# A change to a kernel

A Trainium2 kernel in Tile for eight cores. Each change is traced through the code before it is run; then its result is given, and at the end why.

## The inputs

From the reference program:

~~~python
D_MODEL = 1024
BATCH = 1
SEQ = 512
DEPTH = 1
DEC_BATCH = 1
DEC_SEQ = 2048
PAST_LEN = 128
MIX_WIDTH = D_MODEL
FOURIER_WIDTH = D_MODEL // 2
N_FOURIER_GROUPS = 4
FOURIER_GROUP = FOURIER_WIDTH // N_FOURIER_GROUPS
HEAD_DIM = 64
N_HEADS = (MIX_WIDTH - FOURIER_WIDTH) // HEAD_DIM
N_KV_HEADS = 2
Q_PER_KV = N_HEADS // N_KV_HEADS
ATTN_WIDTH = N_HEADS * HEAD_DIM
KV_WIDTH = N_KV_HEADS * HEAD_DIM
IN_WIDTH = FOURIER_WIDTH + ATTN_WIDTH + 2 * KV_WIDTH
WINDOW = 128
BLOCK = 128
D_FF = 4 * D_MODEL
LN_EPS = 1e-5
DEEPNORM_ALPHA = (2.0 * DEPTH) ** 0.25
DEEPNORM_BETA = (8.0 * DEPTH) ** -0.25
NEG_BIG = -1e30
kernel_name = 'hymba_fnet_swa_alibi_deepnorm_encoder'
_drawn_inputs = setup_float32
def setup_float32(seed: int = 0) -> dict:
    key = jax.random.key(0)
    ks = jax.random.split(key, 16)
    f32 = jnp.float32
    nrm = lambda k, shape, s: jax.random.normal(k, shape, f32) * s
    return {
        'x_prompt': nrm(ks[0], (BATCH, SEQ, D_MODEL), 1.0),
        'x_sample': nrm(ks[1], (DEC_BATCH, DEC_SEQ, D_MODEL), 1.0),
        'ln_emb_g': 1.0 + nrm(ks[2], (D_MODEL,), 0.02),
        'ln_emb_b': nrm(ks[3], (D_MODEL,), 0.02),
        'w_in': nrm(ks[4], (DEPTH, D_MODEL, IN_WIDTH), D_MODEL ** -0.5),
        'w_fourier': nrm(ks[5], (DEPTH, N_FOURIER_GROUPS, FOURIER_GROUP, FOURIER_GROUP), FOURIER_GROUP ** -0.5),
        'sink_logits': nrm(ks[6], (DEPTH, N_HEADS), 0.5),
        'w_out': nrm(ks[7], (DEPTH, MIX_WIDTH, D_MODEL), DEEPNORM_BETA * MIX_WIDTH ** -0.5),
        'ln_mix_g': 1.0 + nrm(ks[8], (DEPTH, D_MODEL), 0.02),
        'ln_mix_b': nrm(ks[9], (DEPTH, D_MODEL), 0.02),
        'w_ff1': nrm(ks[10], (DEPTH, D_MODEL, D_FF), D_MODEL ** -0.5),
        'w_ff2': nrm(ks[11], (DEPTH, D_FF, D_MODEL), DEEPNORM_BETA * D_FF ** -0.5),
        'ln_ffn_g': 1.0 + nrm(ks[12], (DEPTH, D_MODEL), 0.02),
        'ln_ffn_b': nrm(ks[13], (DEPTH, D_MODEL), 0.02),
    }
def setup_float32(seed=0):
    import zlib
    import numpy as np
    out = dict(_drawn_inputs(seed))
    spreads = {}
    factors = {'ln_emb_b': 2.796,
     'sink_logits': 8.0,
     'ln_mix_g': 7.653,
     'ln_mix_b': 7.287,
     'ln_ffn_g': 8.284,
     'ln_ffn_b': 7.924}
    for name, (base, spread) in spreads.items():
        noise = np.random.default_rng([zlib.crc32(name.encode()), seed]).standard_normal(out[name].shape)
        drawn = base * np.exp(spread * noise) if base else spread * noise
        out[name] = __import__('jax').numpy.asarray(drawn.astype(out[name].dtype))
    for name, factor in factors.items():
        out[name] = (out[name] * factor).astype(out[name].dtype)
    return out
def setup_inputs():
    return {k: jnp.asarray(v).astype(jnp.bfloat16) for k, v in setup_float32(0).items()}
~~~

## The kernel

This version passes the check below.

~~~python
import ml_dtypes
import numpy as np
import concourse.bass as bass
import concourse.tile as tile
from concourse import mybir
from concourse.expressions import smax, smin
from concourse.libnrt import (
    PhysicalAddress,
    get_dma_mask_from_physical,
    logical_to_physical_core_id,
)
BF = mybir.dt.bfloat16
F32 = mybir.dt.float32
ALU = mybir.AluOpType
ACTF = mybir.ActivationFunctionType
AX = mybir.AxisListType
GROUPS = [list(range(8))]
ALPHA = 2.0 ** 0.25
EPS = 1e-5
MASK = -2.56e32
CORES = ("core_a", "core_b", "hbm")
def input_shard_spec():
    return {
        "x_sample": (None, CORES, None),
        "x_prompt": (None, CORES, None),
    }
def _tables():
    bf = ml_dtypes.bfloat16
    c = np.arange(128)
    ang = 2 * np.pi * np.outer(c, c) / 128
    C, S = np.cos(ang), np.sin(ang)
    chan = np.zeros((8, 128, 2, 2, 128))
    for r in range(8):
        a, b = r >> 2, (r >> 1) & 1
        phi = (-1.0) ** a * (1j ** b)
        chan[r, :, 0, 0], chan[r, :, 0, 1] = C, S
        chan[r, :, 1, 0] = phi.real * C - phi.imag * S
        chan[r, :, 1, 1] = phi.real * S + phi.imag * C
    seq = np.zeros((2, 128, 2, 2, 4, 512))
    seqp = np.zeros((2, 64, 2, 4, 256))
    for sh in range(2):
        for kk in range(2):
            s = 4 * np.arange(512) + 2 * kk + sh
            for j in range(4):
                th = 2 * np.pi * (np.outer(128 * j + np.arange(128), s) % 2048) / 2048
                seq[sh, :, kk, 0, j] = np.cos(th) / 512
                seq[sh, :, kk, 1, j] = -np.sin(th) / 512
        s = 2 * np.arange(256) + sh
        for j in range(4):
            th = 2 * np.pi * (np.outer(64 * j + np.arange(64), s) % 512) / 512 - (np.pi / 2) * (j >> 1) * sh
            seqp[sh, :, 0, j] = np.cos(th) / 256
            seqp[sh, :, 1, j] = -np.sin(th) / 256
    dist = np.zeros((8, 64, 5, 320))
    for r in range(8):
        for s in range(5):
            if s < 4:
                q = 256 * r + 64 * s + np.arange(64)
                k = 256 * r + 64 * (s - 2) + np.arange(320)
                n = 2048
            else:
                q = 64 * r + np.arange(64)
                k = 64 * min(max(r - 2, 0), 3) + np.arange(320)
                n = 512
            rel = np.abs(k[None, :] - q[:, None])
            ok = (rel <= 128) & (k >= 0)[None, :] & (k < n)[None, :]
            dist[r, :, s] = np.where(ok, -rel, MASK)
    diag = np.zeros((128, 384))
    diag[:, 0:128] = np.eye(128)
    isl = np.zeros((128, 4))
    for i in range(4):
        slope = np.repeat([2.0 ** -(i + 5), 2.0 ** -(i + 1)], 64)
        diag[:, 128 + 64 * i:192 + 64 * i] = slope[:, None] * np.tile(np.eye(64), (2, 1))
        isl[:, i] = 1.0 / slope
    tabs = [np.ascontiguousarray(t.astype(np.float32).astype(bf)) for t in
            (chan.reshape(8, 128, 512), seq.reshape(2, 128, 8192), seqp.reshape(2, 64, 2048),
             dist.reshape(8, 64, 1600), diag, isl)]
    i = np.arange(128)
    pair = np.concatenate([-1.0 / (128 // m) * (i[:, None] % m == i[None, :] % m) for m in (64, 32)], axis=1)
    pair2 = np.concatenate([-1.0 / 1024 * (i[:, None] % m == i[None, :] % m) for m in (64, 32)], axis=1)
    return tabs + [np.ascontiguousarray(t.astype(np.float32)) for t in (pair, pair2)]
def kernel(tc, ins, outs):
    nc = tc.nc
    chan_d, seq_d, seqp_d, dist_d, diag_d, isl_d, pair_d, pair2_d = [
        nc.inline_tensor(t, name=f"tab{i}") for i, t in enumerate(_tables())]
    pid_sp = nc.sync.partition_id()
    pid_v = nc.vector.partition_id()
    prev_v = nc.vector.snap(smax(pid_v, 1) - 1)
    next_v = nc.vector.snap(smin(pid_v + 1, 7))
    win_v = nc.vector.snap(smin(smax(pid_v, 2) - 2, 3))
    sh_sp = nc.sync.snap(pid_sp % 2)
    def load(out, in_):
        return nc.sync.dma_start(out=out, in_=in_)
    def bcast(v, n, p=128):
        return bass.AP(tensor=v.tensor, offset=v.offset, ap=[[0, p], [1, n]])
    xs, xp = ins["x_sample"][0], ins["x_prompt"][0]
    w_in, w_out, w_f = ins["w_in"][0], ins["w_out"][0], ins["w_fourier"][0]
    w_ff1, w_ff2 = ins["w_ff1"][0], ins["w_ff2"][0]
    def vec(name):
        v = ins[name]
        return v[:] if len(v.shape) == 1 else v[0]
    NT = [128, 128, 64]
    NC = [1024, 1024, 512]
    COL = [0, 192, 128]
    SLOT = [0, 1, 3, 4, 2]
    per = tc.alloc_tile_pool(name="per", bufs=1)
    small = tc.alloc_tile_pool(name="small", bufs=2)
    psum = tc.alloc_tile_pool(name="psum", bufs=1, space=bass.MemoryType.PSUM)
    def rtile(t):
        return small.tile([128, NC[t]], F32, name="r", tag="r" if t < 2 else "rp", bufs=2)
    def ps1(shape, dt, name):
        return psum.tile(shape, dt, name=name, tag="b1", bufs=8)
    x0 = [per.tile([128, NC[t]], BF, name=f"x0_{t}", tag=f"x0_{t}") for t in range(3)]
    x1 = [per.tile([128, NC[t]], BF, name=f"x1_{t}") for t in range(3)]
    def vec_tiles(nm, tag):
        return (per.tile([128, 2, 1024], BF, name=f"v{nm}", tag=f"v{tag}"),
                per.tile([128, 2, 512], BF, name=f"w{nm}", tag=f"w{tag}"))
    def load_vec(tiles, nm):
        for i, gb in enumerate("gb"):
            v = vec(f"ln_{nm}_{gb}")
            load(tiles[0][:, i, :], bcast(v, 1024))
            for c in range(2):
                load(tiles[1][64 * c:64 * c + 64, i, :], bcast(v[512 * c:512 * c + 512], 512, 64))
    vec_e = vec_tiles("e", "e")
    vec_m = vec_tiles("m", "m")
    diag = per.tile([128, 384], BF, name="diag")
    pair = per.tile([128, 2, 128], F32, name="pair")
    gbr = per.tile([32, 128], BF, name="gbr")
    gbT = per.tile([128, 32], F32, name="gbT")
    epst = per.tile([128, 1], F32, name="epst")
    x1T = per.tile([128, 8, 320], BF, name="x1T")
    wo = per.tile([128, 8, 1024], BF, name="wo", tag="wo")
    ff1 = [per.tile([128, 8, 1024], BF, name="ff10", tag="ff10")]
    order = tc.manual_schedule(engines={mybir.EngineType.PE, mybir.EngineType.Activation, mybir.EngineType.DVE,
                                        mybir.EngineType.SP, mybir.EngineType.Pool})
    order.__enter__()
    early = tc.alloc_tile_pool(name="early", bufs=1)
    def et(shape, name, dt=BF, tag=None, bufs=None):
        kw = {} if bufs is None else {"bufs": bufs}
        return early.tile(shape, dt, name=name, tag=tag or name, **kw)
    xin = et([128, 2560], "xin")
    x0T = et([128, 8, 320], "x0T")
    win = et([128, 8, 1280], "win")
    chan = et([128, 2, 2, 128], "chan")
    wf = et([128, 4, 128], "wf")
    seq = et([128, 2, 2, 4, 512], "seq")
    seqp = et([64, 2, 4, 256], "seqp")
    KX = et([128, 2, 5, 320], "KX")
    isl = et([128, 4], "isl")
    sinkb = et([128, 4], "sinkb")
    skc = et([128, 2, 4], "skc")
    warm = et([128, 512], "warm", tag="ha")
    qbd = et([128, 4, 5, 128], "qbd")
    VP = et([128, 3, 128], "VP")
    KV = et([128, 8, 704], "KV")
    X = et([128, 2, 8, 256], "X")
    XP = et([64, 8, 256], "XP")
    hf = et([128, 2, 8, 64], "hf")
    hfp = et([128, 8, 32], "hfp")
    cc_ctx = tc.collective(replica_groups=GROUPS, shared_outs=[KV[:], X[:], XP[:], hf[:], hfp[:]], sems=5)
    cc = cc_ctx.__enter__()
    nc.vector.memset(warm[:], 0.0)
    nc.vector.memset(epst[:], EPS)
    nc.gpsimd.memset(skc[:], 0.0)
    nc.gpsimd.memset(VP[64:128, 2, :], 0.0)
    dummy = small.tile([128, 1], F32, name="dummy")
    nc.scalar.activation(dummy[:], epst[:], ACTF.Sqrt)
    xv = [xin[:, 0:1024], xin[:, 1024:2048], xin[:, 2048:2560]]
    load(xv[0], xs[0:128, :])
    load(xv[1], xs[128:256, :])
    for c in range(2):
        load(xv[2][64 * c:64 * c + 64, :], xp[:, 512 * c:512 * c + 512])
    load(diag[:], diag_d[:, :])
    for i, nm in enumerate(["ln_emb_g", "ln_emb_b", "ln_mix_g", "ln_mix_b"]):
        load(gbr[8 * i:8 * i + 8, :], vec(nm).rearrange("(k p) -> k p", p=128))
    load(pair[:].rearrange("p a b -> p (a b)"), pair_d[:, :])
    wv = w_in.rearrange("(k p) f -> p k f", p=128)
    load(win[:, :, 1024:1280], wv[:, :, 1024:1280])
    load(chan[:].rearrange("p a b c -> p (a b c)"), chan_d[bass.ds(pid_sp, 1)].rearrange("o p f -> p (o f)"))
    load(wf[:], w_f.rearrange("g c d -> c g d"))
    load(win[:, :, 0:256], wv[:, :, 0:256])
    load(win[:, :, 256:512], wv[:, :, 256:512])
    load(isl[:], isl_d[:, :])
    for a in range(2):
        load(sinkb[64 - 64 * a:128 - 64 * a, :], bcast(ins["sink_logits"][0][4 * a:4 * a + 4], 4, 64))
    def warm_up(n):
        p = ps1([128, 512], F32, "pwarm")
        for _ in range(n):
            nc.tensor.matmul(p[:], warm[:, 0:128], warm[:], start=True, stop=True)
    slopes = diag[:, 128:384].rearrange("p (i q) -> p i q", i=4)
    for a in range(2):
        rr = slice(64 - 64 * a, 128 - 64 * a)
        nc.gpsimd.tensor_copy(qbd[rr, :, :, 64 * a:64 * a + 64],
                              slopes[rr].unsqueeze(2).to_broadcast([64, 4, 5, 64]))
    warm_up(12)
    def stats(src, ncol):
        nch = ncol // 512
        st = small.tile([128, nch, 6], F32, name="st", tag=f"st{nch}")
        for c in range(nch):
            nc.vector.bn_stats(st[:, c, :], src[:, 512 * c:512 * c + 512])
        return st
    def aggr(st):
        mv = small.tile([128, 2], F32, name="mv")
        nc.vector.bn_aggr(mv[:], st[:].rearrange("p a b -> p (a b)"))
        return mv
    def combine_a(mv):
        nc.vector.scalar_tensor_tensor(mv[:, 1:2], mv[:, 0:1], mv[:, 0:1], mv[:, 1:2], ALU.mult, ALU.add)
    def combine_mm(mv, which=0):
        pp = ps1([128, 2], F32, "pstat")
        nc.tensor.matmul(pp[:], pair[:, which, :], mv[:], start=True, stop=True)
        return pp
    def combine_b(pp):
        nm = small.tile([128, 2], F32, name="nm")
        nc.vector.tensor_copy(nm[:], pp[:])
        nv = small.tile([128, 1], F32, name="nv")
        nc.vector.scalar_tensor_tensor(nv[:], nm[:, 0:1], nm[:, 0:1], nm[:, 1:2], ALU.mult, ALU.add)
        return nm[:, 0:1], nv[:]
    def std(var, scale=1.0):
        rs = small.tile([128, 1], F32, name="rs", bufs=4)
        nc.scalar.activation(rs[:], var, ACTF.Sqrt, bias=epst[:], scale=scale)
        return rs
    def normalize(out, src, mu, rs, neg=False):
        nc.vector.reciprocal(rs[:], rs[:])
        nc.vector.tensor_scalar(out, src, mu, rs[:], ALU.add if neg else ALU.subtract, ALU.mult)
    def transposes(src, t):
        nb = NC[t] // 256
        tps = []
        for e in range(2):
            tp = ps1([128, nb, 128], BF, "tp")
            for b in range(nb):
                c0 = 128 * (nb * e + b)
                nc.tensor.transpose(tp[:, b, :], src[:, c0:c0 + 128], diag[:, 0:128])
            tps.append(tp)
        return tps
    def evac_part(tps, t, e, dst, base, engine, ks=(0, 1, 2, 3)):
        for k in ks:
            if t < 2:
                kk, i = 4 * e + k, tps[e][:, k, :]
            else:
                kk, i = 2 * e + k % 2 + 4 * (k // 2), tps[e][:, k % 2, 64 * (k // 2):64 * (k // 2) + 64]
            g, bb = gbT[:, base + kk:base + kk + 1], gbT[:, base + 8 + kk:base + 9 + kk]
            o = dst[:, kk, COL[t]:COL[t] + NT[t]]
            if engine == "d":
                nc.vector.tensor_scalar(o, i, g, bb, ALU.mult, ALU.add)
            else:
                nc.scalar.activation(o, i, ACTF.Identity, bias=bb, scale=g)
    def evac_scaled(tps, t, dst, base, engines="da"):
        for e in range(2):
            evac_part(tps, t, e, dst, base, engines[e])
    def affine_pool(x, t, vt):
        v = vt[0] if t < 2 else vt[1]
        nc.gpsimd.tensor_tensor(x[:], x[:], v[:, 0, :], ALU.mult)
        nc.gpsimd.tensor_tensor(x[:], x[:], v[:, 1, :], ALU.add)
    junk = small.tile([128, 1024], BF, name="junk", bufs=1)
    s1 = small.tile([128, 2], F32, name="s1")
    nc.scalar.activation(junk[:], xv[1], ACTF.Identity, scale=1.0 / 1024, accum_out=s1[:, 0:1])
    mv0 = aggr(stats(xv[0], 1024))
    stp = stats(xv[2], 512)
    rs0 = std(mv0[:, 1:2])
    nc.scalar.activation(junk[:], xv[1], ACTF.Square, scale=1.0 / 32, accum_out=s1[:, 1:2])
    normalize(x0[0][:], xv[0], mv0[:, 0:1], rs0)
    mvp = aggr(stp)
    pg = ps1([128, 32], BF, "pg")
    nc.tensor.transpose(pg[:], gbr[:], diag[0:32, 0:32])
    nc.scalar.copy(gbT[:], pg[:])
    nv1 = small.tile([128, 1], F32, name="nv1")
    nc.vector.scalar_tensor_tensor(nv1[:], s1[:, 0:1], s1[:, 0:1], s1[:, 1:2], ALU.mult, ALU.subtract)
    rs1 = std(nv1[:], -1.0)
    tp0 = transposes(x0[0], 0)
    combine_a(mvp)
    ppp = combine_mm(mvp)
    warm_up(2)
    normalize(x0[1][:], xv[1], s1[:, 0:1], rs1)
    tp1 = transposes(x0[1], 1)
    warm_up(3)
    evac_part(tp0, 0, 0, x0T, 0, "d", (0, 1))
    evac_part(tp0, 0, 1, x0T, 0, "a")
    mup, varp = combine_b(ppp)
    rsp = std(varp, -1.0)
    evac_part(tp0, 0, 0, x0T, 0, "d", (2, 3))
    normalize(x0[2][:], xv[2], mup, rsp, neg=True)
    evac_scaled(tp1, 1, x0T, 0)
    kvm = et([128, 704], "kvm")
    def v_proj(t):
        p = ps1([128, 128], F32, "pv")
        for k in range(8):
            if t < 2:
                nc.tensor.matmul(p[:], x0T[:, k, COL[t]:COL[t] + 128], win[:, k, 1152:1280],
                                 start=(k == 0), stop=(k == 7))
            else:
                for c in range(2):
                    nc.tensor.matmul(p[64 * c:64 * c + 64], x0T[:, k, 128:192], win[:, k, 1152:1280],
                                     start=(k == 0), stop=(k == 7))
        c0 = [320, 448, 576][t]
        nc.scalar.copy(kvm[:, c0:c0 + 128], p[:])
    v_proj(0)
    mb = et([128, 2, 4, 2, 128], "mb")
    pms = {}
    def mb_mm(sh, ab):
        p = pms[sh, ab] = ps1([128, 512], F32, "pm")
        nc.tensor.matmul(p[:], chan[:, sh, ab, :], wf[:].rearrange("p g d -> p (g d)"), start=True, stop=True)
    def mb_ev(sh, ab):
        (nc.vector.tensor_copy if ab else nc.scalar.copy)(
            mb[:, sh, :, ab, :], pms[sh, ab][:].rearrange("p (g d) -> p g d", g=4))
    tpp = transposes(x0[2], 2)
    mb_mm(0, 0)
    mb_mm(0, 1)
    evac_scaled(tpp, 2, x0T, 0)
    for a in range(2):
        rr = slice(64 - 64 * a, 128 - 64 * a)
        nc.vector.tensor_tensor(skc[rr, a, :], sinkb[rr], isl[rr], ALU.mult)
    v_proj(1)
    v_proj(2)
    def proj(c0):
        p = ps1([128, 320], F32, "pj")
        for k in range(8):
            nc.tensor.matmul(p[:], win[:, k, c0:c0 + 128], x0T[:, k, :], start=(k == 0), stop=(k == 7))
        return p
    mb_ev(0, 0)
    mb_ev(0, 1)
    p = proj(1024)
    nc.vector.tensor_copy(kvm[:, 0:320], p[:])
    sv = seq[:].rearrange("p a b c d -> p (a b c d)")
    def load_seq(q):
        load(sv[:, q * 2048:(q + 1) * 2048],
             seq_d[bass.ds(sh_sp, 1)].rearrange("o p f -> p (o f)")[:, q * 2048:(q + 1) * 2048])
    load_seq(0)
    inc_kv = cc.remote_dma_broadcast_einops(KV[:], kvm[:], remote_sem=cc.sems[0], repeat="R p f -> S p R f")
    nc.gpsimd.memset(win[0:1, 0:1, 512:514], 0.0)
    load(win[:, :, 512:768], wv[:, :, 512:768])
    load(win[:, :, 768:1024], wv[:, :, 768:1024])
    for ab in range(2):
        mb_mm(1, ab)
        mb_ev(1, ab)
    uT = et([128, 4, 320], "uT")
    for g in range(4):
        p = proj(128 * g)
        (nc.vector.tensor_copy if g % 2 else nc.scalar.copy)(uT[:, g, :], p[:])
    nc.scalar.activation(dummy[:], epst[:], ACTF.Exp)
    zs = et([128, 2, 8, 256], "zs", tag="P0")
    zp = et([64, 8, 256], "zp", tag="P1")
    for t in range(3):
        n = NT[t]
        for sh in range(2):
            for gp in range(2):
                p = ps1([128, 2, 256], F32, "pab")
                for g in range(2):
                    nc.tensor.matmul(p[0:n, g, :], uT[:, 2 * gp + g, COL[t]:COL[t] + n],
                                     mb[:, sh, 2 * gp + g].rearrange("p a d -> p (a d)"),
                                     start=(g == 0), stop=True, skip_group_check=True)
                if t < 2:
                    dst = zs[:, t].rearrange("p (g h) f -> p g h f", h=2)[:, 2 * gp:2 * gp + 2, sh, :]
                else:
                    dst = zp[:].rearrange("p (g h) f -> p g h f", h=2)[:, 2 * gp:2 * gp + 2, sh, :]
                (nc.vector.tensor_copy if gp == 0 else nc.scalar.copy)(dst, p[0:n])
    cc.wait_inc(cc.sems[0], inc_kv, acquire=[KV[:]])
    inc_x = []
    for j in range(2):
        inc_x.append(cc.remote_dma_broadcast_einops(X[:, j], zs[:, j], remote_sem=cc.sems[1 + j],
                                                    rearrange="R p S f -> S p R f"))
    inc_xp = cc.remote_dma_broadcast_einops(XP[:], zp[:], remote_sem=cc.sems[3], rearrange="R p S f -> S p R f")
    nc.gpsimd.memset(KX[0:1, 1, 0, 0:2], 0.0)
    for a in (1, 0):
        load(KX[64 - 64 * a:128 - 64 * a, a].rearrange("p s k -> p (s k)"),
             dist_d[bass.ds(pid_sp, 1)].rearrange("o p f -> p (o f)"))
    load_seq(1)
    load_seq(2)
    load_seq(3)
    load(seqp[:].rearrange("p a b c -> p (a b c)"), seqp_d[bass.ds(sh_sp, 1)].rearrange("o p f -> p (o f)"))
    load_vec(vec_e, "emb")
    for j in range(2):
        cc.wait_inc(cc.sems[1 + j], inc_x[j], acquire=[X[:, j]])
    cc.wait_inc(cc.sems[3], inc_xp, acquire=[XP[:]])
    KW = et([128, 4, 128], "KW")
    VW = et([128, 4, 128], "VW")
    nc.vector.tensor_copy(KW[:, 0:1, :], KV[:, bass.ds(prev_v, 1), 192:320])
    nc.vector.tensor_copy(KW[:, 1, :], kvm[:, 0:128])
    nc.vector.tensor_copy(KW[:, 2, :], kvm[:, 192:320])
    nc.vector.tensor_copy(KW[:, 3:4, :], KV[:, bass.ds(next_v, 1), 0:128])
    nc.vector.tensor_copy(VW[:, 0:1, :], KV[:, bass.ds(prev_v, 1), 448:576])
    nc.vector.tensor_copy(VW[:, 1:3, :].rearrange("p a b -> p (a b)"), kvm[:, 320:576])
    nc.vector.tensor_copy(VW[:, 3:4, :], KV[:, bass.ds(next_v, 1), 320:448])
    for a in range(2):
        rr = slice(64 * a, 64 * a + 64)
        for s in range(4):
            nc.vector.tensor_copy(KX[rr, a, s, :], KW[rr].rearrange("p a b -> p (a b)")[:, 64 * s:64 * s + 320])
        nc.vector.tensor_copy(KX[rr, a, 4, :].rearrange("p (r k) -> p r k", r=5),
                              KV[rr, bass.ds(win_v, 5), 128:192])
    nc.vector.tensor_copy(VP[0:64, :, :], KV[0:64, bass.ds(win_v, 5), 576:704][:, 0:5:2, :])
    nc.vector.tensor_copy(VP[64:128, 0:2, :], KV[64:128, bass.ds(win_v, 5), 576:704][:, 1:5:2, :])
    Y = et([128, 2, 4, 256], "Y", tag="mb")
    YP = et([64, 4, 256], "YP", tag="uT")
    V = et([128, 8, 256], "V", tag="xin")
    def fold(j):
        if j == 2:
            nc.gpsimd.tensor_tensor(YP[:], XP[:, 0:4], XP[:, 4:8], ALU.add)
            return
        Vj = V[:, j::2]
        nc.vector.tensor_tensor(Vj, X[:, j, 0:4], X[:, j, 4:8], ALU.add)
        nc.vector.tensor_tensor(Y[:, 0, j::2], V[:, j:4:2], V[:, 4 + j::2], ALU.add)
        nc.vector.tensor_tensor(Y[:, 1, j::2], V[:, j:4:2], V[:, 4 + j::2], ALU.subtract)
    for i in range(4):
        p = ps1([128, 320], F32, "pq")
        for k in range(8):
            for a in range(2):
                c0 = 512 + 256 * a + 64 * i
                nc.tensor.matmul(p[64 * a:64 * a + 64], win[:, k, c0:c0 + 64], x0T[:, k, :],
                                 start=(k == 0), stop=(k == 7))
        pv = p[:].rearrange("p (s q) -> p s q", s=5)
        nc.scalar.activation(qbd[0:64, i, :, 0:64], pv[0:64], ACTF.Copy, scale=0.125)
        nc.scalar.activation(qbd[64:128, i, :, 64:128], pv[64:128], ACTF.Copy, scale=0.125)
    fold(0)
    Pb = [et([128, 4, 448], f"Pb{i}", tag=f"P{i}") for i in range(2)]
    nc.gpsimd.memset(Pb[0][:, :, 384:448], 0.0)
    nc.gpsimd.memset(Pb[1][:, :, 0:64], 0.0)
    ha = et([128, 4, 320], "ha")
    sms, PT, po, sps = {}, {}, {}, {}
    SEQ = [4, 1, 0, 3, 2]
    def S(n):
        s, i = SEQ[n // 4], n % 4
        odd = s % 2
        if i == 0:
            sms[s] = (small.tile([128, 4], F32, name="sm", bufs=5), small.tile([128, 4], F32, name="ngm", bufs=5))
        sm, ngm = sms[s]
        p = ps1([128, 512], F32, "psc")
        sc = 321 if odd else 0
        for a in range(2):
            nc.tensor.matmul(p[64 * a:64 * a + 64, 1:321], qbd[:, i, SLOT[s], 64 * a:64 * a + 64], KX[:, a, s, :],
                             start=True, stop=False, skip_group_check=True)
        for a in range(2):
            nc.tensor.matmul(p[64 * a:64 * a + 64, sc:sc + 1], qbd[:, i, SLOT[s], 64 * a:64 * a + 64],
                             skc[:, a, i:i + 1], start=False, stop=True, skip_group_check=True)
        rng = slice(odd, odd + 321)
        nc.vector.tensor_reduce(ngm[:, i:i + 1], p[:, rng], AX.X, ALU.max, negate=True)
        d0 = 64 if odd else 63
        nc.scalar.activation(Pb[odd][:, i, d0:d0 + 321], p[:, rng], ACTF.Exp, bias=ngm[:, i:i + 1],
                             accum_out=sm[:, i:i + 1])
    def T(s, h):
        odd = s % 2
        tp = ps1([128, 2, 3, 128], BF, "ptp")
        for u in range(2):
            for b in range(3):
                c0 = 128 * b + (0 if odd else 64)
                for c in range(2):
                    nc.tensor.transpose(tp[64 * c:64 * c + 64, u, b, :],
                                        Pb[odd][:, 2 * h + u, c0 + 64 * c:c0 + 64 * c + 64], diag[:, 0:128])
        PT[s, h] = et([128, 2, 3, 128], "PT", bufs=3)
        (nc.scalar.copy if h == 0 and s in (4, 1, 0) else nc.vector.tensor_copy)(PT[s, h][:], tp[:])
    obs = {}
    def PV(s, h):
        if h == 0:
            po[s] = ps1([128, 4, 64], F32, "po")
        for u in range(2):
            for b in range(3):
                vv = VW[:, s // 2 + b, :] if s < 4 else VP[:, b, :]
                for a in range(2):
                    ca = slice(64 * a, 64 * a + 64)
                    nc.tensor.matmul(po[s][ca, 2 * h + u, :], PT[s, h][:, u, b, ca], vv[:, ca],
                                     start=(b == 0), stop=(b == 2), skip_group_check=True)
        if h == 1:
            sm = sms[s][0]
            nc.vector.reciprocal(sm[:], sm[:])
            ob = obs[s] = et([128, 4, 64], "ob", bufs=2)
            nc.vector.tensor_tensor(ob[:], po[s][:], sm[:].unsqueeze(2).to_broadcast([128, 4, 64]), ALU.mult)
    def O(s):
        ob = obs[s]
        tp = ps1([128, 2, 128], BF, "obt")
        for ip in range(2):
            for c in range(2):
                nc.tensor.transpose(tp[64 * c:64 * c + 64, ip, :], ob[:, 2 * ip + c, :], diag[:, 0:128])
        nc.scalar.copy(ha[:, :, 64 * SLOT[s]:64 * SLOT[s] + 64].rearrange("p (a i) q -> p i a q", a=2),
                       tp[:].rearrange("p i (a q) -> p i a q", a=2))
    os_ = et([128, 8, 2, 32, 2], "os")
    op_ = et([128, 8, 32], "op", tag="wf")
    hn = et([128, 4, 320], "hn")
    def F2():
        for kk in range(2):
            p = ps1([128, 512], F32, "pf")
            for jn, j in enumerate([0, 2, 1, 3]):
                for ab in range(2):
                    for c in range(2):
                        c0 = 128 * ab + 64 * c
                        nc.tensor.matmul(p[64 * c:64 * c + 64], Y[:, kk, j, c0:c0 + 64], seq[:, kk, ab, j, :],
                                         start=(jn == 0 and ab == 0), stop=(jn == 3 and ab == 1))
                if jn == 1:
                    yield
            nc.scalar.copy(os_[:, :, :, :, kk], p[:].rearrange("p (s j m) -> p s j m", s=8, j=2))
            yield
        p = ps1([128, 256], F32, "pfp")
        for j in range(4):
            for ab in range(2):
                nc.tensor.matmul(p[:], YP[:, j, 128 * ab:128 * ab + 128], seqp[:, ab, j, :],
                                 start=(j == 0 and ab == 0), stop=(j == 3 and ab == 1))
        nc.vector.tensor_copy(op_[:], p[:].rearrange("p (s m) -> p s m", s=8))
        a2a2()
        yield
    wov = w_out.rearrange("(k p) f -> p k f", p=128)
    f1v = w_ff1.rearrange("(k p) f -> p k f", p=128)
    def load_ff1(c):
        for q in range(4):
            load(ff1[c][:, :, 256 * q:256 * q + 256], f1v[:, :, 1024 * c + 256 * q:1024 * c + 256 * q + 256])
    def a2a2():
        osv = os_[:].rearrange("p s j m k -> p s j (m k)")
        inc = 0
        for j in range(2):
            inc += cc.remote_dma_broadcast_einops(hf[:, j], osv[:, :, j], remote_sem=cc.sems[4],
                                                  rearrange="R p S f -> S p R f")
        inc += cc.remote_dma_broadcast_einops(hfp[:], op_[:], remote_sem=cc.sems[4],
                                              rearrange="R p S f -> S p R f")
        nc.gpsimd.memset(wo[0:1, 0:1, 0:2], 0.0)
        for q in [2, 3, 0, 1]:
            load(wo[:, 2 * q:2 * q + 2, :], wov[:, 2 * q:2 * q + 2, :])
        load_ff1(0)
        load_vec(vec_m, "mix")
        affine_pool(x0[2], 2, vec_e)
        cc.wait_inc(cc.sems[4], inc, acquire=[hf[:], hfp[:]])
        for j in range(2):
            nc.gpsimd.tensor_copy(hn[:, :, 192 * j:192 * j + 128].rearrange("p g (u h) -> p g u h", h=2),
                                  hf[:, j].rearrange("p (g h) u -> p g u h", h=2))
        nc.gpsimd.tensor_copy(hn[:, :, 128:192].rearrange("p g (u h) -> p g u h", h=2),
                              hfp[:].rearrange("p (g h) u -> p g u h", h=2))
        affine_pool(x0[1], 1, vec_e)
    res = {}
    def w_out_ln(t):
        r = rtile(t)
        nch = NC[t] // 512
        st = small.tile([128, nch, 6], F32, name="st", tag=f"st{nch}")
        for half in range(nch):
            p = ps1([128, 512], F32, "pwo")
            for ki in range(8):
                k = (ki + 4) % 8 if t == 2 else ki
                lhsT = (ha[:, k - 4] if k >= 4 else hn[:, k])[:, COL[t]:COL[t] + NT[t]]
                kw = dict(start=(ki == 0), stop=(ki == 7), skip_group_check=True)
                if t == 1:
                    nc.tensor.matmul(p[:], lhsT, wo[:, k, 512 * half:512 * half + 512], **kw)
                else:
                    for c in range(2):
                        f0 = 512 * (half if t == 0 else c)
                        nc.tensor.matmul(p[64 * c:64 * c + 64, :], lhsT[:, 64 * c:64 * c + 64] if t == 0 else lhsT,
                                         wo[:, k, f0:f0 + 512], **kw)
                if ki % 4 == 3:
                    yield
            cs = slice(512 * half, 512 * half + 512)
            nc.vector.scalar_tensor_tensor(r[:, cs], x0[t][:, cs], ALPHA, p[:], ALU.mult, ALU.add)
            nc.vector.bn_stats(st[:, half, :], r[:, cs])
            if half == nch - 1:
                res[t] = (r, aggr(st))
            yield
    units = [(s, h) for s in SEQ for h in range(2)]
    f2, wp, w0, w1 = F2(), w_out_ln(2), w_out_ln(0), w_out_ln(1)
    fill = {-1: [f2], 0: [f2], 1: [f2], 2: [f2], 3: [f2], 7: [wp], 8: [w0], 9: [wp]}
    fold(2)
    affine_pool(x0[0], 0, vec_e)
    for j in range(-2, 10):
        if j >= 0:
            T(*units[j])
        for n in (2 * j + 4, 2 * j + 5):
            if n < 20:
                S(n)
        if j == -2:
            fold(1)
        for gen in fill.get(j, []):
            next(gen)
        if j == 8:
            nc.scalar.activation(dummy[:], epst[:], ACTF.Sqrt)
        if j >= 1:
            PV(*units[j - 1])
        if j >= 3 and j % 2 == 1:
            O(SEQ[(j - 3) // 2])
    PV(*units[9])
    next(wp)
    rp, mvp = res[2]
    combine_a(mvp)
    next(w0)
    next(w0)
    O(SEQ[4])
    next(w0)
    ppp = combine_mm(mvp)
    next(w0)
    mup, varp = combine_b(ppp)
    rsp = std(varp, -1.0)
    normalize(x1[2][:], rp[:], mup, rsp, neg=True)
    next(w0)
    r0, mv0 = res[0]
    rs0 = std(mv0[:, 1:2])
    next(w1)
    tpp = transposes(x1[2], 2)
    evac_scaled(tpp, 2, x1T, 16, "aa")
    normalize(x1[0][:], r0[:], mv0[:, 0:1], rs0)
    next(w1)
    next(w1)
    next(w1)
    next(w1)
    tp0 = transposes(x1[0], 0)
    evac_scaled(tp0, 0, x1T, 16)
    next(w1)
    r1, mv1 = res[1]
    rs1 = std(mv1[:, 1:2])
    normalize(x1[1][:], r1[:], mv1[:, 0:1], rs1)
    cc_ctx.__exit__(None, None, None)
    early.release()
    late = tc.alloc_tile_pool(name="late", bufs=1, reuse_waits="tile")
    ff1 += [late.tile([128, 8, 1024], BF, name=f"ff1{c}", tag=f"ff1{c}") for c in range(1, 4)]
    for c in range(1, 4):
        load_ff1(c)
    ff2 = late.tile([128, 32, 1024], BF, name="ff2")
    hT = per.tile([128, 32, 320], BF, name="hT", tag="wo")
    vec_f = vec_tiles("f", "e")
    load_vec(vec_f, "ffn")
    vec_q = per.tile([128, 2, 256], BF, name="vec_q", tag="x0_1")
    for i, gb in enumerate("gb"):
        for c in range(4):
            load(vec_q[32 * c:32 * c + 32, i, :], bcast(vec(f"ln_ffn_{gb}")[256 * c:256 * c + 256], 256, 32))
    pair2 = late.tile([128, 2, 128], F32, name="pair2")
    load(pair2[:].rearrange("p a b -> p (a b)"), pair2_d[:, :])
    f2v = w_ff2.rearrange("(k p) f -> p k f", p=128)
    for q in range(16):
        load(ff2[:, 2 * q:2 * q + 2, :], f2v[:, 2 * q:2 * q + 2, :])
    def ffn1(f, lo, hi):
        p = ps1([128, hi - lo], F32, "pff")
        for k in range(8):
            nc.tensor.matmul(p[:], ff1[f // 8][:, k, 128 * (f % 8):128 * (f % 8) + 128], x1T[:, k, lo:hi],
                             start=(k == 0), stop=(k == 7))
        rl = small.tile([128, 320], BF, name="rl", bufs=3)
        nc.scalar.activation(rl[:, lo:hi], p[:], ACTF.Relu)
        nc.vector.tensor_tensor(hT[:, f, lo:hi], rl[:, lo:hi], rl[:, lo:hi], ALU.mult)
    for f in range(8):
        ffn1(f, 128, 192)
    for f in range(6):
        ffn1(f, 0, 128)
    tp1 = transposes(x1[1], 1)
    evac_scaled(tp1, 1, x1T, 16)
    for f in range(6, 8):
        ffn1(f, 0, 128)
    for t in range(3):
        affine_pool(x1[t], t, vec_m)
    xrt = per.tile([128, 2, 512], BF, name="xrt", tag="x0_0")
    xqt = per.tile([128, 2, 256], BF, name="xqt", tag="x0_2")
    xr = [xrt[:, 0, :], xrt[:, 1, :], xqt[:, 0, :], xqt[:, 1, :]]
    for i in range(2):
        for c in range(2):
            load(xr[i][64 * c:64 * c + 64, :], x1[1][64 * i:64 * i + 64, 512 * c:512 * c + 512])
    for i in range(2):
        for c in range(4):
            p0 = 64 * (c // 2) + 32 * i
            load(xr[2 + i][32 * c:32 * c + 32, :], x1[2][p0:p0 + 32, 256 * (c % 2):256 * (c % 2) + 256])
    for f in range(8):
        ffn1(f, 192, 320)
    for f in range(8, 32):
        ffn1(f, 0, 320)
    def gather(cc, sem, y, recv):
        for arm in tc.SwitchCoreId([mybir.EngineType.Pool], n=512):
            rank = arm.logical % 8
            base = arm.logical - rank
            me = arm.pa.phys
            phys = [logical_to_physical_core_id(base + k, arm.node_id_4 & 1, trn_type="TRN2") for k in range(8)]
            if rank:
                pa = PhysicalAddress.from_phys(phys[0])
                cc.remote_dma(recv[:, rank], y, remote_sem=sem, pid=pa.pnc, routing_id=pa.rid,
                              dma_engine_mask=get_dma_mask_from_physical(me, phys[0]))
            else:
                cc.wait_entry_barrier(synchronizes=[recv[:, 1:8]])
                tot = sum(bin(get_dma_mask_from_physical(phys[k], me)).count("1") for k in range(1, 8))
                cc.wait_inc(sem, tot, acquire=[recv[:, 1:8]])
    CW = [1024, 512, 512, 256, 256]
    CT = [128, 64, 64, 32, 32]
    C0 = [0, 192, 256, 128, 160]
    recvs = []
    for n in range(5):
        recv = (per if n == 0 else late).tile([128, 8, CW[n]], BF, name=f"recv{n}", tag=f"ff1{n}")
        nc.gpsimd.memset(recv[:, 1:8].bitcast(mybir.dt.uint32), 0)
        recvs.append(recv)
    def ffn2_part(n, p, ks):
        m, w = CT[n], CW[n]
        for k in ks:
            for c in range(128 // m):
                nc.tensor.matmul(p[m * c:m * c + m, :], hT[:, k, C0[n]:C0[n] + m], ff2[:, k, w * c:w * c + w],
                                 start=(k == 0), stop=(k == 31), skip_group_check=True)
    late_stores = []
    def send(n):
        recv = recvs[n]
        gather(cc, cc.sems[n], recv[:, 0], recv)
        if n == 0:
            load(outs[1][0].rearrange("(r j p) d -> j p r d", r=8, j=2)[0], recv[:])
            return
        m = CT[n]
        if n < 3:
            ov = outs[1][0].rearrange("(r j k) (c d) -> j c k r d", r=8, j=4, c=2)[n + 1]
        else:
            ov = outs[0][0].rearrange("(r j k) (c d) -> j c k r d", r=8, j=2, c=4)[n - 3]
        for c in range(128 // m):
            if n < 3 or c % 2 == 0:
                load(ov[c], recv[m * c:m * c + m])
            else:
                late_stores.append((ov[c], recv[m * c:m * c + m]))
    def flush():
        for o, i in late_stores:
            nc.scalar.dma_start(out=o, in_=i)
        late_stores.clear()
    def finish0(r, mv):
        y = recvs[0][:, 0, :]
        normalize(y, r[:], mv[:, 0:1], std(mv[:, 1:2]))
        nc.vector.tensor_tensor(y, y, vec_f[0][:, 0, :], ALU.mult)
        nc.vector.tensor_tensor(y, y, vec_f[0][:, 1, :], ALU.add)
        send(0)
    def finish(n, r, mv):
        w = CW[n]
        vv = vec_f[1] if n < 3 else vec_q
        g, b = vv[:, 0, :], vv[:, 1, :]
        pp = ps1([128, 2], F32, "pstat")
        nc.tensor.matmul(pp[:], pair2[:, 0 if n < 3 else 1, :], mv[:], start=True, stop=True)
        rg = late.tile([128, w], F32, name="rg")
        nc.vector.tensor_tensor(rg[:], r[:], g, ALU.mult)
        nv = small.tile([128, 1], F32, name="nv")
        nm = small.tile([128, 2], F32, name="nm")
        nc.vector.tensor_copy(nm[:], pp[:])
        nc.vector.scalar_tensor_tensor(nv[:], nm[:, 0:1], nm[:, 0:1], nm[:, 1:2], ALU.mult, ALU.add)
        rs = std(nv[:], -1.0)
        nc.vector.scalar_tensor_tensor(rg[:], g, nm[:, 0:1], rg[:], ALU.mult, ALU.add)
        nc.vector.reciprocal(rs[:], rs[:])
        flush()
        nc.vector.scalar_tensor_tensor(recvs[n][:, 0, :], rg[:], rs[:], b, ALU.mult, ALU.add)
        send(n)
    with tc.collective(replica_groups=GROUPS, shared_outs=[v[:] for v in recvs], sems=5) as cc:
        r = rtile(0)
        st = small.tile([128, 2, 6], F32, name="stf")
        for c in range(2):
            p = ps1([128, 512], F32, "pf2")
            cs = slice(512 * c, 512 * c + 512)
            for k in range(32):
                nc.tensor.matmul(p[:], hT[:, k, 0:128], ff2[:, k, cs], start=(k == 0), stop=(k == 31))
            nc.vector.scalar_tensor_tensor(r[:, cs], x1[0][:, cs], ALPHA, p[:], ALU.mult, ALU.add)
            nc.vector.bn_stats(st[:, c, :], r[:, cs])
        finish0(r, aggr(st))
        prev = None
        for n in range(1, 5):
            w = CW[n]
            p = ps1([128, w], F32, "pf2h")
            r = small.tile([128, w], F32, name="rp", tag="rp", bufs=2)
            k0 = 12 if n < 3 else 14
            ffn2_part(n, p, range(k0))
            if prev is not None:
                finish(*prev)
            ffn2_part(n, p, range(k0, 32))
            mv = small.tile([128, 2], F32, name="mvs")
            nc.vector.scalar_tensor_tensor(r[:], xr[n - 1], ALPHA, p[:], ALU.mult, ALU.add, accum_out=mv[:, 0:1])
            sq = late.tile([128, w], BF, name="sq")
            nc.scalar.activation(sq[:], r[:], ACTF.Square, accum_out=mv[:, 1:2])
            prev = (n, r, mv)
        finish(*prev)
        flush()
    order.__exit__(None, None, None)
    late.release()
    psum.release()
    small.release()
    per.release()
~~~

## The check

Each version is built for the chip and then run in the instruction-level simulator with its race detector on. The run must end, and the outputs must be finite and agree with the reference within bounds. A version can fail by a data race, a semaphore race, a deadlock, NaN or inf, wrong values, a read of memory that it has not written, or a refusal by the build. The simulator fills memory that was never written with NaN and refuses most reads of bytes that still belong to an earlier tile. Tile gives a tile its slot at its first write; tiles of one tag take their slots in the order in which the code first writes them, while other ready work may be reordered; a deadlock over slots is found when the kernel is built.

## Change 1, to the kernel above

~~~diff
--- before.py
+++ after.py
@@ -219,8 +219,7 @@
         nc.scalar.activation(rs[:], var, ACTF.Sqrt, bias=epst[:], scale=scale)
         return rs
     def normalize(out, src, mu, rs, neg=False):
-        nc.vector.reciprocal(rs[:], rs[:])
-        nc.vector.tensor_scalar(out, src, mu, rs[:], ALU.add if neg else ALU.subtract, ALU.mult)
+        nc.vector.tensor_scalar(out, src, mu, rs[:], ALU.add if neg else ALU.subtract, ALU.divide)
     def transposes(src, t):
         nb = NC[t] // 256
         tps = []
@@ -594,8 +593,6 @@
     evac_scaled(tp0, 0, x1T, 16)
     next(w1)
     r1, mv1 = res[1]
-    rs1 = std(mv1[:, 1:2])
-    normalize(x1[1][:], r1[:], mv1[:, 0:1], rs1)
     cc_ctx.__exit__(None, None, None)
     early.release()
     late = tc.alloc_tile_pool(name="late", bufs=1, reuse_waits="tile")
@@ -625,6 +622,9 @@
         nc.vector.tensor_tensor(hT[:, f, lo:hi], rl[:, lo:hi], rl[:, lo:hi], ALU.mult)
     for f in range(8):
         ffn1(f, 128, 192)
+        if f == 3:
+            rs1 = std(mv1[:, 1:2])
+            normalize(x1[1][:], r1[:], mv1[:, 0:1], rs1)
     for f in range(6):
         ffn1(f, 0, 128)
     tp1 = transposes(x1[1], 1)
@@ -711,14 +711,11 @@
         rg = late.tile([128, w], F32, name="rg")
         nc.vector.tensor_tensor(rg[:], r[:], g, ALU.mult)
         nv = small.tile([128, 1], F32, name="nv")
-        nm = small.tile([128, 2], F32, name="nm")
-        nc.vector.tensor_copy(nm[:], pp[:])
-        nc.vector.scalar_tensor_tensor(nv[:], nm[:, 0:1], nm[:, 0:1], nm[:, 1:2], ALU.mult, ALU.add)
+        nc.vector.scalar_tensor_tensor(nv[:], pp[:, 0:1], pp[:, 0:1], pp[:, 1:2], ALU.mult, ALU.add)
         rs = std(nv[:], -1.0)
-        nc.vector.scalar_tensor_tensor(rg[:], g, nm[:, 0:1], rg[:], ALU.mult, ALU.add)
-        nc.vector.reciprocal(rs[:], rs[:])
+        nc.vector.scalar_tensor_tensor(rg[:], g, pp[:, 0:1], rg[:], ALU.mult, ALU.add)
         flush()
-        nc.vector.scalar_tensor_tensor(recvs[n][:, 0, :], rg[:], rs[:], b, ALU.mult, ALU.add)
+        nc.vector.scalar_tensor_tensor(recvs[n][:, 0, :], rg[:], rs[:], b, ALU.divide, ALU.add)
         send(n)
     with tc.collective(replica_groups=GROUPS, shared_outs=[v[:] for v in recvs], sems=5) as cc:
         r = rtile(0)
~~~

### Trace

1. The hunks, in order.
- Hunk 1, `normalize`: drops `reciprocal(rs, rs)`; the second op of `tensor_scalar` becomes `ALU.divide` with pointer scalar `rs` (tag `rs`, bufs=4, fp32 SBUF). All seven callers are touched.
- Hunk 2: removes `std(mv1[:, 1:2])` and `normalize(x1[1], r1, ...)` from before `cc_ctx.__exit__` and `early.release()`.
- Hunk 3: puts both after `ffn1(3, 128, 192)`. Touches `r1` (tag `r`, bufs=2), `mv1` (tag `mv`, bufs=2), `rs`, `x1[1]`.
- Hunk 4, `finish`: removes tile `nm` and its copy; `nv` is computed from `pp` (PSUM, tag `b1`, [128, 2] fp32) as in0, scalar and in1; the `rg` update takes `pp[:, 0:1]` as scalar; the reciprocal goes; the last op uses `ALU.divide` as op0.

2. Hunk 1, arithmetic. Before: `(src - mu) * (1/rs)`. After: `(src - mu) / rs`. Does any other line read `rs` expecting the reciprocal? `rs0`, `rs1`, `rsp` are each read only by one `normalize`. `rs = sqrt(scale*var + EPS)`, so the divisor is near 1 for the embedding inputs and never zero. Operand order is tensor op scalar, as the existing `subtract` with `mu` shows, so the quotient is src over rs. Values differ by rounding only.

3. Hunk 1, legality. The Trainium skill, "VectorE: DVE Perf Modes", describes divide ALU operations as the iterative hardware that Reciprocal runs on slices 0-1 with a repeat count. Whether `divide` is accepted as op1 of `tensor_scalar` or op0 of `scalar_tensor_tensor`, the Trainium skill does not say. It stays an open possibility of refusal and carries no weight of proof. Both scalars, `mu` and `rs`, are fp32, so the dtype is shared.

4. Hunk 1, neighbours. The ScalarE write of `rs` is now read directly by the `tensor_scalar` on VectorE. It is a read after write on a pool tile, which Tile orders with a semaphore. No manual wait goes with the removed reciprocal.

5. Hunks 2 and 3, lifetimes. Do the moved lines touch a released pool? `rtile` returns `small.tile(...)`, `aggr` returns `small.tile([128, 2], F32, name="mv")`, `x1` is in `per`, `epst` is in `per`. `early.release()` frees none of these. None is in the `shared_outs` of the first collective.

6. Slot reuse of `r` and `mv`. Tag `r`, 2 slots: `r0` (t=0), `r1` (t=1), then `r = rtile(0)` inside the second collective, which needs the slot of `r0`, already read by `normalize(x1[0]...)`. Tag `mv`, 2 slots, in order of first write: `mv0`, `mvp` (embedding), `mvp`, `mv0`, `mv1` (mix), then `aggr(st)` in `finish0(r, aggr(st))`. The third mix tile `mv1` needs the slot of mix `mvp`, released after `combine_mm`. Between the old and new place only loads and `ffn1` run, and `ffn1` allocates `pff` and `rl`. No tile of tags `r`, `mv` or `rs` is written in that stretch, so nothing waits for the slots held longer.

7. Readers of `x1[1]`. `tp1 = transposes(x1[1], 1)`, `affine_pool(x1[t], t, vec_m)` and the `xr` loads all come after the loop `for f in range(8): ffn1(f, 128, 192)`. The write occurs on trip f=3, once. Trips f=0..7 read `x1T[:, k, 128:192]`, written by `evac_scaled(tpp, 2, x1T, 16, "aa")`; the next loop reads columns 0:128, written from `tp0`. Columns 192:320 are first read after `evac_scaled(tp1, 1, x1T, 16)`. Every read finds its bytes written.

8. Cycle check on the new position. ScalarE order: Relu f=3, Sqrt, Relu f=4. VectorE order: square f=3, normalize, square f=4. The Sqrt needs `mv1`, produced earlier on VectorE; normalize needs the Sqrt. `hT` has tag `wo` and waits for the last `wo` matmul; `vec_q` has tag `x0_1` and waits for the `scalar_tensor_tensor` in `w_out_ln(1)`. Neither depends on the moved pair. All edges point forward.

9. Hunk 4, the `nv` line: `scalar_tensor_tensor(nv[:], pp[:, 0:1], pp[:, 0:1], pp[:, 1:2], ALU.mult, ALU.add)`. The positions are out, in0, scalar, in1. in0 is `pp[:, 0:1]`, a tensor input in PSUM; in1 is `pp[:, 1:2]`, a second tensor input in PSUM. The Trainium skill, "PSUM — Partial Sum Buffer", states that a VectorE instruction may take at most one tensor input from PSUM, that pointer scalars do not count, and that given two the chip reads the second as zeros without an error. Does the [128, 1] shape make in0 or in1 a pointer scalar? No: only the third argument is passed as the scalar. The copy into `nm` was what kept both streams in SBUF. The operand pair is illegal for the engine, on all four calls n=1..4.

10. What the line yields if it runs as the chip does. `pair2` holds -1/1024 on matching partitions, so `pp[:, 0]` = -mean and `pp[:, 1]` = -E[r²]. Intended `nv` = mean² - E[r²] = -var, and `std(nv, -1.0)` gives sqrt(var + 1e-5). With in1 read as zero, `nv` = mean², and the argument is 1e-5 - mean². For any row with |mean| above 0.0032 it is negative. Here `r` = 1.19·x1 + FFN output, with `ln_mix_b` spread about 0.146 and `ln_mix_g` spread about 0.153; averaged over 1024 columns each gives about 0.005, so many rows exceed the bound. The result would be NaN. The line is therefore broken either way: refused as a forbidden operand, or NaN at run time. The builder's check is not among the printed lines.

11. The `rg` update: in0 `g` and in1 `rg` are in SBUF, both starting at partition 0; `pp[:, 0:1]` is a pointer scalar in PSUM, which the rule in step 9 exempts. Value: g·(-mean) + r·g, as before.

12. Bank use. `pp` is now held until the `rg` update. Its readers are both on VectorE, after the matmul; the open accumulation `pf2h` of the next n is a separate `b1` tile and so in another bank. Two or three of 8 slots are live. No collision, no slot cycle.

13. Last line of `finish`: `(rg / rs) + b` equals the former `rg * (1/rs) + b`. `rs` is written by `std` on ScalarE and read only here. Tag `nm` keeps its two uses in `combine_b`.

14. Weighing. Hunks 2 and 3 close on steps 5 to 8. The divide is arithmetically right, with legality unshown. The `nv` line breaks a stated operand rule on every schedule, and the fault is visible from the operands alone, so it is met at build before any simulation. Forecast: the build refuses the kernel for two PSUM tensor inputs on one VectorE instruction, with the divide as a second possible ground; NaN ranks next should the line be let through.

Verdict before the run: the build refuses it (chance of passing: 5 in 100).

### Result

The version was refused by the build.

~~~text
ValueError: I-2702: both tensor inputs of this Vector instruction are in PSUM, and the engine takes the second as zeros. Copy one of them to SBUF first
I-2702 was traced at kernel.py:798
~~~

## Trying a fix

Step 9 found this. I-2702 names its PSUM pair: in0 `pp[:, 0:1]` and in1 `pp[:, 1:2]` in the `nv` line of `finish`, likely line 798. One must lie in SBUF; `nv` itself can take the in1 column, without `nm`.

~~~diff
--- before.py
+++ after.py
@@ -712,5 +712,6 @@
         nc.vector.tensor_tensor(rg[:], r[:], g, ALU.mult)
         nv = small.tile([128, 1], F32, name="nv")
-        nc.vector.scalar_tensor_tensor(nv[:], pp[:, 0:1], pp[:, 0:1], pp[:, 1:2], ALU.mult, ALU.add)
+        nc.vector.tensor_copy(nv[:], pp[:, 1:2])
+        nc.vector.scalar_tensor_tensor(nv[:], pp[:, 0:1], pp[:, 0:1], nv[:], ALU.mult, ALU.add)
         rs = std(nv[:], -1.0)
         nc.vector.scalar_tensor_tensor(rg[:], g, pp[:, 0:1], rg[:], ALU.mult, ALU.add)
~~~

Only in0 remains a PSUM tensor input, since the scalar does not count, and `nv` still becomes mean² - E[r²]. Writing `nv` over its own in1 has the form of `combine_a`. No tile is added. The refusal came after `normalize` had been traced with `ALU.divide`, but a later build stage may still refuse divide, or the simulator may reject it in the last line of `finish`. A pass is likely. Chance of passing: 83 in 100.

The patched version stopped with an error in the simulator.

~~~text
concourse.bass_interp.WorkerFailure: Worker process crashed during simulation: 1 (exit code 1), 2 (exit code 1), 3 (exit code 1), 4 (exit code 1), 5 (exit code 1), 6 (exit code 1), 7 (exit code 1), 8 (exit code 1)
Worker 1 raised NotImplementedError: DVE TensorScalarPtr wait:S[Activation_88]>=3 out=[dt.bfloat16@x0_0_107_set:[[1024, 128], [1, 1024]]] in=[dt.bfloat16@xin_130_set:[[2560, 128], [1, 1024]], dt.float32@mv_197_set:[[2, 128], [1, 1]], dt.float32@rs_201_set:[[1, 128], [1, 1]]] op0=AluOpType.subtract reverse0=False op1=AluOpType.divide reverse1=False apply_transpose=False is_tensor_scalar_addr=False is_scalar_tensor_tensor=False is_tensor_tensor_scan=False negate_second_output=False  update:S[DVE_88]++1 layer=timed_kernel: divide has no VectorE implementation on trn2 (neuron-cc rejects it); use G [cut]
(The other workers' errors are in this exception's `raised`, and on stderr.)
~~~

### A second try, on top of the first

The first patch cured its fault: the build no longer refuses the kernel, and a second fault shows. The simulator stops at a `TensorScalarPtr` with op0 subtract and op1 divide, from `xin` to `x0_0`, with `mv` and `rs` as scalars: the embedding `normalize(x0[0][:], ...)`, the first call. Its wait for 3 fits the dummy Sqrt, the Identity and the Sqrt that writes `rs0`. Divide has no VectorE implementation on trn2, and hunk 1 put it there; step 3 left this open. Hunk 4 has the same slip as op0 of the last line of `finish`. Each place needs the reciprocal of `rs` and a multiply. The cut hint likely names GpSimd, but keeping VectorE leaves the engine order and uses forms that passed. The moved pair and the direct PSUM reads stay.

~~~diff
--- before.py
+++ after.py
@@ -220,5 +220,6 @@
         return rs
     def normalize(out, src, mu, rs, neg=False):
-        nc.vector.tensor_scalar(out, src, mu, rs[:], ALU.add if neg else ALU.subtract, ALU.divide)
+        nc.vector.reciprocal(rs[:], rs[:])
+        nc.vector.tensor_scalar(out, src, mu, rs[:], ALU.add if neg else ALU.subtract, ALU.mult)
     def transposes(src, t):
         nb = NC[t] // 256
@@ -717,5 +718,6 @@
         nc.vector.scalar_tensor_tensor(rg[:], g, pp[:, 0:1], rg[:], ALU.mult, ALU.add)
         flush()
-        nc.vector.scalar_tensor_tensor(recvs[n][:, 0, :], rg[:], rs[:], b, ALU.divide, ALU.add)
+        nc.vector.reciprocal(rs[:], rs[:])
+        nc.vector.scalar_tensor_tensor(recvs[n][:, 0, :], rg[:], rs[:], b, ALU.mult, ALU.add)
         send(n)
     with tc.collective(replica_groups=GROUPS, shared_outs=[v[:] for v in recvs], sems=5) as cc:
~~~

No divide is left in the kernel, and both places return to the arithmetic of the passing version. Tile orders the reciprocal between the Sqrt and its reader. What remains new is the moved `std` and `normalize` pair, whose lifetimes steps 5 to 8 bear out, and `pp` as tensor and scalar operand, which the build already took. A PSUM scalar in the `rg` update is the chief remaining risk, and a small one. Chance of passing: 93 in 100.

The patched version passed the check.

The run confirms both cures for the check, though the patched version was not run on a chip. It gives up `ALU.divide` at both places and keeps a one-column copy in place of `nm`. The moved pair and the PSUM scalars stay and passed only together, so neither hunk is proven alone. The GpSimd reading and line 798 in the tries are guesses.

## Why change 1 failed

The deciding rule is in the message and in the Trainium skill, "PSUM — Partial Sum Buffer": a VectorE instruction takes at most one tensor input from PSUM, and pointer scalars do not count. Before the change, `nc.vector.tensor_copy(nm[:], pp[:])` protected the line; `combine_b` keeps its copy.

The second fault has its own rule, which the simulator's message gives: `ALU.divide` has no VectorE implementation on trn2. `reciprocal` followed by `ALU.mult` had kept both places clear of it.

On a chip. The build refuses this version, so no program exists and nothing reaches a chip.

The trace in hindsight. Step 9 decided the build's refusal, and it holds. Step 10 left open whether the builder checks this and used rough estimates of the row mean; the message settles that the check exists, and the NaN path is not run. Step 3 left `ALU.divide` open; the simulator settled it against the change once the first fault was gone. Step 14 named it as a possible second ground at build, but it showed only in the simulator. The patched version keeps the moved `normalize` and the PSUM scalar in the `rg` update, and it passes the check with what steps 5 to 8, 11 and 12 allow.

To carry over. When a change removes a PSUM-to-SBUF copy and points a VectorE instruction at the PSUM tile, sort its operands by argument position into tensor inputs and pointer scalars. At most one tensor input may lie in PSUM, and a [128, 1] shape does not make in0 or in1 a scalar. Check also that the engine has each ALU operation the change brings in: a build that stops at one fault says nothing of the next.
